# A change to a kernel

A Trainium2 kernel in raw Bass. Each change is traced through the code before it is run; then its result is given, and at the end why.

## The inputs

From the reference program:

~~~python
D_MODEL = 1024
BATCH = 1
SEQ = 256
DEPTH = 1
GRID_W = 64
CTX_LEN = 256
N_MIXERS = 2
N_CONV_LAYERS = (DEPTH + N_MIXERS - 1) // N_MIXERS
N_DELTA_LAYERS = DEPTH // N_MIXERS
CONV_WIDTH = 31
DN_HEADS = 8
DN_HEAD_DIM = D_MODEL // DN_HEADS
DN_SHORT_CONV = 5
DN_CHUNK = 64
N_DIRS = 2
DN_QKV = 3 * D_MODEL
DN_IN = 4 * D_MODEL + 2 * N_DIRS * DN_HEADS
FFN_HIDDEN = 4 * D_MODEL
EPS = 1e-6
DEPTH_2 = 2
BLOCK_Q = 128
MLA_HEADS = 6
MLA_Q_LORA = 384
MLA_KV_LORA = 256
MLA_NOPE = 64
MLA_ROPE = 32
MLA_V = 64
ROPE_THETA = 10000.0
DSA_HEADS = 5
DSA_DIM = 64
IDX_HEADS = 8
IDX_DIM = 64
DSA_TOPK = 256
SB_HEADS = 5
SB_DIM = 64
REL_BUCKETS = 32
REL_MAX_DIST = 128
D_FF = -(-8 * D_MODEL // (3 * 256)) * 256
PLE_DIM = 256
MIX_WIDTH = MLA_HEADS * MLA_V + DSA_HEADS * DSA_DIM + SB_HEADS * SB_DIM
D_IN = sum(IN_SPLITS)
_drawn_inputs = setup_inputs
def setup_inputs(seed=0):
    out = dict(first_inputs(seed))
    for name, value in second_inputs(seed + 1).items():
        if name != "x":
            out[name + "_2"] = value
    return out
def setup_inputs(seed=0):
    import zlib
    import numpy as np
    out = dict(_drawn_inputs(seed))
    spreads = {}
    factors = {'norm1_g': 5.307,
     'norm2_g': 3.363,
     'conv_b_pw1': 5.529,
     'conv_b_dw': 3.539,
     'conv_ln_g': 4.745,
     'conv_ln_b': 5.328,
     'conv_b_pw2': 4.036,
     'mla_q_norm_2': 7.229,
     'mla_kv_norm_2': 3.897,
     'ple_norm_2': 4.545}
    for name, (base, spread) in spreads.items():
        noise = np.random.default_rng([zlib.crc32(name.encode()), seed]).standard_normal(out[name].shape)
        drawn = base * np.exp(spread * noise) if base else spread * noise
        out[name] = __import__('jax').numpy.asarray(drawn.astype(out[name].dtype))
    for name, factor in factors.items():
        out[name] = (out[name] * factor).astype(out[name].dtype)
    return out
~~~

## The kernel

This version passes the check below. Parts that the changes do not touch are left out, as marked.

~~~python
from contextlib import ExitStack
import numpy as np
import concourse.bass as bass
from concourse import mybir
F32 = mybir.dt.float32
F32R = mybir.dt.float32r
BF16 = mybir.dt.bfloat16
ALU = mybir.AluOpType
ACT = mybir.ActivationFunctionType
AX = mybir.AxisListType
P = 128
D = 1024
KT = D // P
SEQ = 256
NB = SEQ // P
# ... lines 16 to 27 left out
QUARTER = D // 4
FFN1 = 4 * D
MLP_CHUNK = 512
MLP_CHUNKS = FFN1 // MLP_CHUNK
HM, NOPE, ROPE, VD = 6, 64, 32, 64
HALF = ROPE // 2
QK = NOPE + ROPE
QL, KVL = 384, 256
HD = 5
HI = 8
HS = 5
DH = 64
# ... lines 40 to 43 left out
FF_CHUNKS = DFF // FF_CHUNK
# ... lines 45 to 48 left out
SPLIT_SLOTS = 3
# ... lines 50 to 59 left out
UKV_COLS = HM * (NOPE + VD)
# ... lines 61 to 110 left out
    for layer in range(LAYERS):
# ... lines 112 to 127 left out
    at, split, plain, landed, holder = 0, 0, 0, [0] * EARLY_SLOTS, [None] * EARLY_SLOTS
# ... lines 129 to 150 left out
SUM_AT = [(6, 0)] * GROUPS + [(3, QUARTER)] + [(6, 0)] * 3
SPLIT_ROWS = (8, 9, 10, 11)
# ... lines 153 to 174 left out
def build(nc, stream, x, p_t, vectors, rows, rel, consts, dft_tables, taps, tap_bias, out):
    ctx = ExitStack()
    with ctx:
# ... lines 178 to 189 left out
        xs = sb("xs", [P, NB, D])
# ... lines 191 to 210 left out
        row_inv = sb("row_inv", [P, 12])
# ... lines 212 to 218 left out
        ps = ctx.enter_context(nc.psum_tensor("ps", [P, 8, 512], F32))
# ... lines 220 to 231 left out
        one = carve([("u", NB * D), ("yb", SEGS * CHUNK), ("wc", D), ("dft", DFT), ("sig", NB * CHUNK), ("xf", GROUP_KT * SEQ),
                     ("stage", 4 * QUARTER), ("sel", P), ("sel1", 1), ("csb", KT * 32), ("g1", D), ("g2", D),
                     ("vec", V_END), ("scale_in", 2 * KT), ("cols", 6 * KT), ("rel_row", HOT), ("stats", NB * CHUNKS * 6), ("ln", NB * 4 + 1), ("warm", 1), ("ones", P)], limit=16512 - (EARLY_SLOTS - RAW_SLOTS) * SLOT)
# ... lines 235 to 263 left out
        two = carve([("Z", 3072), ("X", 2304), ("Y", 2304), ("iqT", 4 * SEQ), ("ikT", SEQ), ("work", 3 * P),
                     ("dT", 3 * SEQ), ("dkT", SEQ), ("sT", 6 * SEQ), ("vals", NB * (SV + DH)),
                     ("mv", NB * HM * VD), ("qT", HM * SEQ), ("kT", HM * SEQ)])
# ... lines 267 to 276 left out
        pmT = [two["Y"][:, 1536:2304], two["Y"][:, 0:1536]]
        pd = [two["X"][:, 1280:1920].rearrange("p (h k) -> p h k", h=HD),
              two["X"][:, 0:1280].rearrange("p (h k) -> p h k", h=HD)]
        pdT = [two["Y"][:, 1280:1920], two["Y"][:, 0:1280]]
# ... lines 281 to 289 left out
        mv = two["mv"].rearrange("p (b h d) -> p b h d", b=NB, h=HM)
# ... lines 291 to 298 left out
        skew = nc.dram_tensor("skew", (HD, P * 3 * P), F32, kind="Internal").ap()
# ... lines 300 to 312 left out
        S = {n: sem(n) for n in names}
# ... lines 314 to 316 left out
        def block_product(eng, first, value, b, stage, n=0):
            if b == 0:
                eng.wait_ge(S[first], value)
# ... lines 320 to 322 left out
        SB_GROUPS = ((slice(0, 3), slice(5, 8)), (slice(3, 5), slice(0, 2)))
# ... lines 324 to 364 left out
        def _(sp):
            def weights(units):
                for u in units:
# ... lines 368 to 377 left out
                    src = stream[u["offset"]:u["offset"] + P * n].rearrange("(p n) -> p n", p=P)
                    sp.dma_start(raw_of(u, n), src).then_inc(landed[u["slot"]], 16)
            def row(dst, name, s):
                sp.dma_start(dst, rows[name].partition_broadcast(P)).then_inc(S[s], 16)
# ... lines 382 to 413 left out
            for head in range(HD):
                sp.dma_start(skew[head].rearrange("(p d) -> p d", p=P), rel_dram[head].partition_broadcast(P)).then_inc(S["out_skew"], 16)
            at, end = end, units_of("w1", 5)[0]["index"]
            weights(UNITS[at:end])
            sp.wait_ge(S["out_skew"], 16 * HD)
            for slot, head in enumerate(ORDER5):
                src = skew[head, P - 1:P - 1 + P * (3 * P - 1)].rearrange("(p d) -> p d", p=P)[:, 0:2 * P]
                sp.dma_start(bias[:, slot, :], src).then_inc(S["in_skew"], 16)
            at, end = end, units_of(("mla", 0))[0]["index"]
            weights(UNITS[at:end])
            for layer in range(LAYERS):
# ... lines 425 to 433 left out
                sp.wait_ge(S["mix_d"], 2 * layer + 2)
# ... lines 435 to 440 left out
            sp.dma_start(out[0:P, :], xs[:, 0, :]).then_inc(S["outs"], 16)
            for c in range(2):
                cs = slice(c * CHUNK, (c + 1) * CHUNK)
                sp.wait_ge(S["xs_ready"], xsval(LAST, 1) + c)
                sp.dma_start(out[P:2 * P, cs], xs[:, 1, cs]).then_inc(S["outs"], 16)
            sp.wait_ge(S["outs"], 48)
        @block.scalar
        def _(act):
            fed = [0]
            def feed(unit, ahead=LOOKAHEAD):
                while fed[0] < min(unit["s"] + 1 + ahead, len(SPLIT)):
                    u = SPLIT[fed[0]]
                    act.wait_ge(landed[u["slot"]], u["landed"])
# ... lines 454 to 532 left out
            for i in range(1, GROUPS):
# ... lines 534 to 536 left out
                if i == 2:
                    act.wait_ge(S["rel_ps"], 1)
                    nc.scalar.activation(rel_row, ps[0:HD, 7, 0:HOT], ACT.Copy).then_inc(S["toep_done"], 1)
# ... lines 540 to 601 left out
            for j in range(MLP_CHUNKS):
# ... lines 603 to 614 left out
                dst = xh if j == MLP_CHUNKS - 1 else gh
# ... lines 616 to 623 left out
            for layer in range(LAYERS):
# ... lines 625 to 643 left out
                nc.scalar.activation(gh[:].rearrange("p k m -> p (k m)"), ps[:, 0:3, :].rearrange("p a c -> p (a c)")[:, 0:5 * SEQ],
# ... lines 645 to 647 left out
                nc.scalar.activation(ikT, ps[:, 3, 0:SEQ], ACT.Copy).then_inc(S["ikT_done"], 1)
                nc.scalar.activation(vals, ps[:, 6:8, 0:SV + DH], ACT.Copy).then_inc(S["val_evac"], 1)
# ... lines 650 to 654 left out
                for b in range(NB):
                    nc.scalar.activation(q7[:, b, 0:HM, :].rearrange("p h d -> p (h d)").rearrange("p (a c) -> p a c", a=2),
                                         ps[:, 2 * b:2 * b + 2, 0:UQ_COLS // 2], ACT.Copy).then_inc(S["q7_done"], 1)
                act.wait_ge(S["isc_ps"], 2 * layer + 1)
                nc.scalar.activation(relu1, ps[:, 4:8, :].rearrange("p a (t q) -> p (a t) q", t=2), ACT.Relu,
                                     scale=DH ** -0.5).then_inc(S["relu_i"], 1)
                feed(last_of(("uq", layer)))
                act.wait_ge(S["isc_ps"], 2 * layer + 2)
                nc.scalar.activation(relu0, ps[:, 4:6, :].rearrange("p a (t q) -> p (a t) q", t=4), ACT.Relu,
                                     scale=DH ** -0.5).then_inc(S["relu_i"], 1)
# ... lines 665 to 668 left out
                for b in range(NB):
                    nc.scalar.activation(kfull[:, b, :, NOPE:QK], q7[:, b, HM:HM + 1, NOPE:QK].broadcast_to([P, HM, ROPE]),
# ... lines 671 to 674 left out
                nc.scalar.activation(dT[0:DH, 2, :], ps[0:DH, 7, 0:SEQ], ACT.Copy).then_inc(S["dsa_evac"], 1)
                nc.scalar.activation(dkT[DH:P, :], ps[DH:P, 7, 0:SEQ], ACT.Copy).then_inc(S["dsa_evac"], 1)
                nc.scalar.activation(dkT[0:DH, :], ps[DH:P, 7, 0:SEQ], ACT.Copy).then_inc(S["dsa_evac"], 1)
                nc.scalar.activation(sT[0:DH, 4, :], ps[0:DH, 7, SEQ:2 * SEQ], ACT.Copy, scale=DH ** -0.5).then_inc(S["dsa_evac"], 1)
                nc.scalar.activation(sT[0:DH, 5, :], ps[DH:P, 7, SEQ:2 * SEQ], ACT.Copy).then_inc(S["dsa_evac"], 1)
# ... lines 680 to 684 left out
                for i, b in enumerate((1, 0)):
                    act.wait_ge(S["m_nm"], 2 * layer + i + 1)
                    for hh in range(HM):
                        src = (ps[:, 0:3, :].rearrange("p a (t k) -> p (a t) k", t=2)[:, hh, :] if b else
                               ps[:, 3:5, :].rearrange("p a (t k) -> p (a t) k", t=4)[:, hh, :])
                        k = HM * b + hh
                        nc.scalar.activation(pm[b][:, hh, :], src, ACT.Exp, scale=QK ** -0.5, bias=neg_max[:, k:k + 1],
# ... lines 692 to 695 left out
                nc.scalar.activation(sT[:, 0:2, :], ps[:, 6, :].rearrange("p (t q) -> p t q", t=2), ACT.Copy,
                                     scale=DH ** -0.5).then_inc(S["sb_evac"], 1)
                nc.scalar.activation(sT[:, 2:4, :], ps[:, 7, :].rearrange("p (t q) -> p t q", t=2),
                                     ACT.Copy).then_inc(S["sb_evac"], 1)
                feed(last_of(("sb", layer)))
                for g, (heads, banks) in enumerate(SB_GROUPS):
                    at = len(SB_GROUPS) * layer + g + 1
                    act.wait_ge(S["s_z"], at)
                    nc.scalar.activation(sbt[:, heads, :], ps[:, banks, 0:3 * P], ACT.Softplus).then_inc(S["s_sp"], 1)
                for g, (heads, banks) in enumerate(SB_GROUPS):
                    act.wait_ge(S["s_zs"], len(SB_GROUPS) * layer + g + 1)
                    nc.scalar.activation(sbt[:, heads, :], ps[:, banks, 0:3 * P], ACT.Exp).then_inc(S["s_w"], 1)
                for i, b in enumerate((1, 0)):
                    act.wait_ge(S["d_nm"], 2 * layer + i + 1)
                    for k in range(HD):
                        c, head = HD * b + k, HD * b + ORDER5[k]
# ... lines 712 to 718 stand in the diff
                squares(n + 1, 0)
                feed(units_of(("gu", layer))[0], 0)
                high_T(t + 2, 0)
                feed(units_of(("gu", layer))[1], 0)
                squares(n + 1, 1)
                nc.scalar.activation(half_var[:, spare], pow_half[:, 0:1], ACT.Silu)
                high_T(t + 2, 1)
                for j in range(FF_CHUNKS):
                    feed(last_of(("gu", layer), j))
                    for b in range(NB):
                        k = FF_CHUNKS * layer + j
                        block_product(act, "gu_ps", k + 1, b, ("gu", layer), j)
                        if k:
# ... lines 732 to 746 left out
                    dst = xh if j == FF_CHUNKS - 1 else gh
                    for b in range(NB):
                        act.wait_ge(S["hidT_ps"], 2 * (FF_CHUNKS * layer + j) + b + 1)
                        nc.scalar.activation(dst[:, 0:2, b * P:(b + 1) * P],
# ... lines 751 to 781 left out
        def _(pool):
# ... lines 783 to 810 left out
            for layer in range(LAYERS):
# ... lines 812 to 814 left out
                nc.gpsimd.tensor_scalar(lvar[:, :, 0], lss[:, :, 0], 1.0 / QL, EPS, ALU.mult, ALU.add).then_inc(S["lora_var"], 1)
                nc.gpsimd.tensor_scalar(lvar[:, :, 1], lss[:, :, 1], 1.0 / KVL, EPS, ALU.mult, ALU.add).then_inc(S["lora_var"], 1)
# ... lines 817 to 823 left out
        def _(dve):
            fed = [0]
            def feed(unit, ahead=LOOKAHEAD):
                while fed[0] < min(unit["s"] + 1 + ahead, len(SPLIT)):
                    u = SPLIT[fed[0]]
                    n = u["kts"] * u["cols"]
                    slot = u["s"] % SPLIT_SLOTS
# ... lines 831 to 834 left out
            def edge_variance(e, b):
                if e == 0:
# ... lines 837 to 841 left out
                    nc.vector.scalar_tensor_tensor(out=half_var[:, at + 1:at + 2], in0=half_var[:, at:at + 1], scalar=EPS,
                                                   in1=half_ss[:, at + 2:at + 3], op0=ALU.mult, op1=ALU.add).then_inc(S["res_step"], 1)
# ... lines 844 to 852 left out
            def normalise(e, n, b, *pieces):
# ... lines 854 to 856 left out
                src = xs if e == 0 else h
                for cs in pieces or (slice(0, D),):
                    nc.vector.scalar_tensor_tensor(out=xs[:, b, cs], in0=src[:, b, cs], scalar=rstd[:, k:k + 1],
                                                   in1=gain[:, n % 2, cs], op0=ALU.mult, op1=ALU.mult).then_inc(S["xs_ready"], 1)
# ... lines 861 to 876 left out
            nc.vector.tensor_copy(one["sel"], one["sel1"].broadcast_to([P, P])).then_inc(S["sel_step"], 1)
            for b in range(NB):
                dve.wait_ge(S["rstd_done"], nval(0, b))
                nc.vector.tensor_scalar(xs[:, b, :], h[:, b, :], rstd[:, b:b + 1], None, ALU.mult).then_inc(S["xs_ready"], 1)
# ... lines 881 to 890 left out
            def columns(g):
                ks = slice(GROUP_KT * g, GROUP_KT * (g + 1))
                bank, at = SUM_AT[g]
                dve.wait_ge(S["col_sums"], g + 1)
                nc.vector.tensor_tensor(in_sum[:, ks], ps[:, bank, at:at + GROUP_KT], in_bias[:, ks], ALU.add).then_inc(S["sum_in"], 1)
# ... lines 896 to 898 left out
                nc.vector.tensor_tensor(in_scale[:, ks], in_sum[:, ks], vec[:, V_GAIN + ks.start:V_GAIN + ks.stop],
                                        ALU.mult).then_inc(S["cols_done"], 1)
            def group_input(i):
# ... lines 902 to 909 left out
                for k in range(GROUP_KT):
                    kk = ks.start + k
                    nc.vector.tensor_scalar(xf[:, k, :], xnT[:, kk, :], in_scale[:, kk:kk + 1], in_shift[:, kk:kk + 1],
                                            ALU.mult, ALU.add).then_inc(S["xf_done"], 1)
# ... lines 914 to 921 left out
            def gated(c):
                for b in range(NB):
                    dve.wait_ge(S["sig_done"], NB * c + b + 1)
                    nc.vector.tensor_tensor(glu[:, b, c * CHUNK:(c + 1) * CHUNK], ps[:, 4 * c + 2 * b, :], sig[:, b, :],
                                            ALU.mult).then_inc(S["glu_done"], 1)
            def filtered(c, *segments):
                for s in segments:
# ... lines 929 to 931 left out
                    nc.vector.tensor_tensor(yb[0:MODES, s, :], ps[0:MODES, 4 * c + s, :], wc[0:MODES, c * CHUNK:(c + 1) * CHUNK],
                                            ALU.mult).then_inc(S["modes_done"], 1)
# ... lines 934 to 942 left out
            def partial_sums(r):
                u = MODS[SPLIT_ROWS[r]]
                dve.wait_ge(landed[u["slot"]], u["landed"])
                w = raw_of(u, SLOT).rearrange("p (k c) -> p k c", k=KT)
                dst = stage[:, SPLIT_ROWS[r] % 4, :]
                nc.vector.tensor_scalar(dst, w[:, 0, :], vec[:, V_C:V_C + 1], None, ALU.mult).then_inc(S["partial"], 1)
# ... lines 949 to 967 left out
            for dst, c in ((ident16[:], C_ID), (masks16[:, 0, :], C_CAUSAL), (masks16[:, 1, :], C_STRICT)):
                nc.vector.tensor_copy(dst, table[:, c:c + P]).then_inc(S["masks_done"], 1)
# ... lines 970 to 977 left out
            nc.vector.scalar_tensor_tensor(out=ln_off, in0=ln_mv[:, 0, 0:1], scalar=-1.0, in1=ln_rstd[:, 0:1], op0=ALU.mult,
                                           op1=ALU.mult).then_inc(S["ln_shift"], 1)
            dve.wait_ge(S["ln_rstd"], 2)
            nc.vector.tensor_scalar(xs[:, 1, :], ps[:, 2:4, :].rearrange("p a c -> p (a c)"), ln_mv[:, 1, 0:1], ln_rstd[:, 1:2],
                                    ALU.subtract, ALU.mult).then_inc(S["xc_ready1"], 1)
# ... lines 983 to 997 left out
            def residual(b, done, value, stage, index, n):
# ... lines 999 to 1003 left out
                nc.vector.tensor_tensor(xs[:, b, :], h[:, b, :], gain[:, n % 2, :], ALU.mult).then_inc(S["xs_ready"], 1)
            dve.wait_ge(S["row_evac"], 4)
            for b in range(NB):
                for c in range(2):
# ... lines 1008 to 1013 left out
                    nc.vector.tensor_tensor(xs[:, b, cs], ps[:, at, :], one["g1"][:, cs], ALU.mult).then_inc(S["res_step"], 1)
# ... lines 1015 to 1022 left out
            for b in range(NB):
                dve.wait_ge(S["rstd_done"], nval(1, b))
                nc.vector.tensor_scalar(xs[:, b, :], h[:, b, :], rstd[:, 2 + b:3 + b], None, ALU.mult).then_inc(S["xs_ready"], 1)
# ... lines 1026 to 1040 left out
            def mlp_piece(b, c):
# ... lines 1042 to 1047 left out
                nc.vector.tensor_tensor(xs[:, b, cs], ps[:, at, :], one["g2"][:, cs], ALU.mult).then_inc(S["res_step"], 1)
                rstep[0] += 1
                dve.wait_ge(S["res_step"], rstep[0])
                nc.vector.tensor_tensor(h[:, b, cs], xs[:, b, cs], h[:, b, cs], ALU.add).then_inc(S["edge_h"], 1)
                dve.wait_ge(S["edge_h"], edge_value(0, b, c))
                dve.wait_ge(S["in_gain"], 16)
                nc.vector.tensor_tensor(xs[:, b, cs], h[:, b, cs], gain[:, 0, cs], ALU.mult).then_inc(S["edge_f"], 1)
            def gate_piece(layer, b, c):
# ... lines 1056 to 1059 left out
                nc.vector.tensor_tensor(sg[:, b, cs], sg[:, b, cs], pp[:, b, cs], ALU.mult).then_inc(S["gmul"], 1)
# ... lines 1061 to 1067 left out
            for layer in range(LAYERS):
# ... lines 1069 to 1082 left out
                if layer == 0:
                    for b in range(NB):
                        nc.vector.scalar_tensor_tensor(out=h[:, b, :], in0=h[:, b, :], scalar=rstd[:, b:b + 1], in1=gain[:, 0, :],
                                                       op0=ALU.mult, op1=ALU.mult).then_inc(S["h_ready"], 1)
# ... lines 1087 to 1090 left out
                for b in range(NB):
                    for c, (a, z) in enumerate(((0, QL), (QL, QL + KVL))):
                        nc.vector.scalar_tensor_tensor(out=cn[:, b, a:z], in0=ps[:, 2 * b + c, 0:z - a],
                                                       scalar=lrstd[:, b, c:c + 1], in1=lora_gain[:, a:z],
                                                       op0=ALU.mult, op1=ALU.mult).then_inc(S["cn_done"], 1)
                nc.vector.tensor_scalar(iw[:], ps[:, 1:4:2, KVL + ROPE:KVL + ROPE + HI], HI ** -0.5, None, ALU.mult).then_inc(S["iw_done"], 1)
                feed(last_of(("val", layer)))
                product(dve, ("val", layer))
                for c in range(2):
                    nc.vector.tensor_copy(ikd[:, :, c * DH:(c + 1) * DH], ps[:, 6:8, SV + DH:VAL_COLS]).then_inc(S["ikd_done"], 1)
# ... lines 1101 to 1108 left out
                def index_scores(b):
# ... lines 1110 to 1113 left out
                    for k in range(HI):
                        if k:
                            dve.wait_ge(S["isc_step"], istep[0])
                        head = order[k]
                        in1 = work[b] if k else (cmask if b else cmask[:, P:])
                        nc.vector.scalar_tensor_tensor(out=work[b], in0=r[:, k, :], scalar=iw[:, b, head:head + 1],
                                                       in1=in1, op0=ALU.mult, op1=ALU.add).then_inc(S["isc_step"], 1)
# ... lines 1121 to 1136 left out
                for b in range(NB):
                    src = ps[:, 2 * b:2 * b + 2, 0:UKV_COLS // 2].rearrange("p a (h d) -> p a h d", h=3)
                    nc.vector.tensor_copy(mv[:, b, :, :].rearrange("p (a h) d -> p a h d", a=2),
                                          src[:, :, :, NOPE:NOPE + VD]).then_inc(S["kv_done"], 1)
                    nc.vector.tensor_copy(kfull[:, b, :, 0:NOPE].rearrange("p (a h) d -> p a h d", a=2),
                                          src[:, :, :, 0:NOPE]).then_inc(S["kv_done"], 1)
# ... lines 1143 to 1146 left out
                co = cosines.rearrange("p b (a d) -> p b a d", a=1).broadcast_to([P, NB, 7, HALF])
                si = sines.rearrange("p b (a d) -> p b a d", a=1).broadcast_to([P, NB, 7, HALF])
                for i, (xx, cs) in enumerate(((x1, co), (x2, si), (x1, si), (x2, co))):
                    nc.vector.tensor_tensor(rt[:, i], xx, cs, ALU.mult).then_inc(S["rope_t"], 1)
# ... lines 1151 to 1161 left out
                for i, b in enumerate((1, 0)):
                    dve.wait_ge(S["m_sc"], 2 * layer + i + 1)
                    src = (ps[:, 0:3, :].rearrange("p a (t k) -> p (a t) k", t=2) if b else
                           ps[:, 3:5, :].rearrange("p a (t k) -> p (a t) k", t=4)[:, 0:HM, :])
                    nc.vector.tensor_reduce(row_max[:, HM * b:HM * (b + 1)], src, AX.X, ALU.max).then_inc(S["m_step"], 1)
                    dve.wait_ge(S["m_step"], 3 * layer + i + 1)
                    nc.vector.tensor_scalar(neg_max[:, HM * b:HM * (b + 1)], row_max[:, HM * b:HM * (b + 1)],
                                            -QK ** -0.5, None, ALU.mult).then_inc(S["m_nm"], 1)
                top_keys(2, 7)
                dve.wait_ge(S["m_pT_ps"], 2 * layer + 1)
                nc.vector.tensor_copy(pmT[1], ps[:, 0:3, :].rearrange("p a c -> p (a c)")).then_inc(S["m_pT"], 1)
                top_keys(7, TOPK // 8)
                dve.wait_ge(S["m_pT_ps"], 2 * layer + 2)
                nc.vector.tensor_copy(pmT[0], ps[:, 3:5, :].rearrange("p a c -> p (a c)")[:, 0:HM * P]).then_inc(S["m_pT"], 1)
# ... lines 1176 to 1194 stand in the diff
                def dsa_scores(i, b):
                    nk = P * (b + 1)
# ... lines 1197 to 1204 stand in the diff
                    dve.wait_ge(S["d_step"], 4 * layer + 2 * i + 1)
                    dve.wait_ge(S["sel_done"], 2 * layer + 2)
                    chosen = work[b].rearrange("p (a k) -> p a k", a=1).broadcast_to([P, HD, nk])
                    nc.vector.tensor_tensor(pd[b], pd[b], chosen, ALU.add).then_inc(S["d_step"], 1)
# ... lines 1209 to 1224 stand in the diff
                residual(0, "wo_ps", layer + 1, ("wo", layer), 0, n + 1)
                feed(units_of(("gu", layer))[0], 0)
                low_T(t + 2, 0)
                residual(1, "wo_ps", layer + 1, ("wo", layer), 0, n + 1)
                feed(units_of(("gu", layer))[1], 0)
                low_T(t + 2, 1)
                for j in range(FF_CHUNKS):
                    feed(last_of(("gu", layer), j))
                    for b in range(NB):
                        k = FF_CHUNKS * layer + j
                        dve.wait_ge(S["silu_g"], 2 * k + b + 1)
                        if j:
                            dve.wait_ge(S["hidT_ps"], 2 * (k - 1) + b + 1)
                        scale = rstd[:, 2 * ((n + 1) % 2) + b:2 * ((n + 1) % 2) + b + 1]
                        nc.vector.scalar_tensor_tensor(out=hid2[:, b, :], in0=ps[:, gate_bank(j, b), FF_CHUNK:2 * FF_CHUNK],
                                                       scalar=scale, in1=silu2[:, b, :], op0=ALU.mult,
                                                       op1=ALU.mult).then_inc(S["hid_g"], 1)
# ... lines 1242 to 1269 left out
        def _(pe):
# ... lines 1271 to 1278 left out
            def three(out, ah, al, wh, wl, start, stop, skip=False, activation_first=True):
                ins = None
                passes = ((ah, wh), (al, wh), (ah, wl))
                for i, (a, w) in enumerate(passes):
# ... lines 1283 to 1286 left out
            def token_major(units, ah, al, columns, place, done=None, opened=False, waits=None, closed=True, together=(), between=None):
# ... lines 1288 to 1313 left out
            def closing_pair(units, ah, al, finished, k_last):
                first, last = units
# ... lines 1316 to 1358 left out
            def quarters(m):
                u = MODS[m]
                pe.wait_ge(landed[u["slot"]], u["landed"])
# ... lines 1362 to 1368 left out
            def column_sums(g):
                scale_unit, shift_unit = COLUMN_UNITS[g]
                bank, first = SUM_AT[g]
# ... lines 1372 to 1382 left out
            def row_sum(r):
                v, q, m = (2, r, ROW_UNITS[r]) if r < 4 else (5, r - 4, ROW_UNITS[r])
                dst = ps[:, 3 if r < 4 else 1, 0:QUARTER]
# ... lines 1386 to 1402 left out
            def pw1_part(c, i, b, ks):
                u = units_of(("pw1", c))[i]
                n = u["kts"] * u["cols"]
                slot = u["s"] % SPLIT_SLOTS
# ... lines 1407 to 1459 left out
            for i in range(GROUPS):
# ... lines 1461 to 1470 left out
                if i == 1:
                    pe.wait_ge(S["in_rel"], 32)
                    nc.tensor.matmul(ps[0:HD, 7, 0:HOT], rb, hot, start=True, stop=True).then_inc(S["rel_ps"], 1)
# ... lines 1474 to 1610 left out
            for layer in range(LAYERS):
# ... lines 1612 to 1699 left out
                for hh in range(HM):
                    for b in range(NB):
                        at = hh * SEQ + b * P
                        ins = nc.tensor.transpose(ps[0:QK, at // 512, at % 512:at % 512 + P], q7[:, b, hh, :], ident)
# ... lines 1704 to 1706 left out
                for hh in range(HM):
                    for b in range(NB):
                        at = hh * SEQ + b * P
                        ins = nc.tensor.transpose(ps[0:QK, 3 + at // 512, at % 512:at % 512 + P], kfull[:, b, hh, :], ident)
# ... lines 1711 to 1717 left out
                for b in (1, 0):
                    nk = P * (b + 1)
                    for hh in range(HM):
                        at = hh * nk
                        bank = (0 if b else 3) + at // 512
                        nc.tensor.matmul(ps[:, bank, at % 512:at % 512 + nk], qT[0:QK, hh, b * P:(b + 1) * P], kT[0:QK, hh, 0:nk],
                                         start=True, stop=False, skip_group_check=True)
                        at += nk - P
                        ins = nc.tensor.matmul(ps[:, bank, at % 512:at % 512 + P], ident16[:], masks16[:, 0, :],
# ... lines 1727 to 1729 left out
                pe.wait_ge(S["m_exp"], 2 * HM * layer + HM)
                for hh in range(HM):
                    for k in range(2):
                        at = (2 * hh + k) * P
                        ins = nc.tensor.transpose(ps[:, at // 512, at % 512:at % 512 + P], pm[1][:, hh, k * P:(k + 1) * P], ident)
                ins.then_inc(S["m_pT_ps"], 1)
                rows_of = [(slice(0, DH), 0, 2), (slice(DH, P), 0, 2), (slice(0, DH), 1, 3), (slice(DH, P), 1, 3),
                           (slice(0, DH), 4, 5)]
                def group_heads(g):
                    heads, banks = SB_GROUPS[g]
                    return [(hh, banks.start + hh - heads.start) for hh in range(heads.start, heads.stop)]
                def logits(g):
                    heads = group_heads(g)
                    for pair in (heads[0:2], heads[2:]):
                        for hh, bank in pair:
                            r, tq, tk = rows_of[hh]
                            nc.tensor.matmul(ps[:, bank, 0:2 * P], sT[r, tk, 0:P], sT[r, tq, :], start=True, stop=False,
                                             skip_group_check=True)
                        for hh, bank in pair:
                            r, tq, tk = rows_of[hh]
                            nc.tensor.matmul(ps[:, bank, 2 * P:3 * P], sT[r, tk, P:2 * P], sT[r, tq, P:2 * P], start=False,
                                             stop=False, skip_group_check=True)
                    for hh, bank in heads:
                        for c in (0, 2):
                            ins = nc.tensor.matmul(ps[:, bank, c * P:(c + 1) * P], ident16[:], masks16[:, 1, :], start=False,
                                                   stop=True, skip_group_check=True)
                    ins.then_inc(S["s_z"], 1)
                def logit_sums(g):
                    pe.wait_ge(S["s_sp"], len(SB_GROUPS) * layer + g + 1)
                    for hh, bank in group_heads(g):
                        for dst, w, src in ((slice(0, 2 * P), tri, slice(0, 2 * P)), (slice(P, 2 * P), neg_ones[:], slice(2 * P, 3 * P)),
                                            (slice(2 * P, 3 * P), tri, slice(2 * P, 3 * P))):
                            ins = nc.tensor.matmul(ps[:, bank, dst], w, sbt[:, hh, src], start=False, stop=True,
                                                   skip_group_check=True)
                    ins.then_inc(S["s_zs"], 1)
                pe.wait_ge(S["sb_evac"], 2 * (layer + 1))
                logits(0)
                pe.wait_ge(S["m_exp"], 2 * HM * (layer + 1))
                for hh in range(HM):
                    at = hh * P
                    ins = nc.tensor.transpose(ps[:, 3 + at // 512, at % 512:at % 512 + P], pm[0][:, hh, :], ident)
# ... lines 1771 to 1803 stand in the diff
                        else:
                            ins = nc.tensor.matmul(o, sbt[:, hh, 0:P], sv[:, 0, hh * DH:(hh + 1) * DH], start=True, stop=True)
                    ins.then_inc(S["s_o"], 1)
                def sparse_T(b):
                    nkt = b + 1
                    pe.wait_ge(S["d_exp"], 2 * HD * layer + (HD if b else 2 * HD))
# ... lines 1810 to 1845 stand in the diff
                        transposes_T(t + 2, 0)
                token_major(units_of(("wo", layer)), xh, xl, halves, lambda b, i: ps[:, 2 * b + i, :],
                            done=lambda ins: ins.then_inc(S["wo_ps"], 1), waits=xT(t + 1), together=(1, 3), between=mid_wo)
                def hidden_T(j):
                    k_ = FF_CHUNKS * layer + j
                    for b in range(NB):
                        pe.wait_ge(S["hid_g"], 2 * k_ + b + 1)
                        if j:
                            pe.wait_ge(S["gl_done"], glv + 1 + 2 * (j - 1) + b + 1)
                        for k in range(2):
                            ins = nc.tensor.transpose(ps[:, 6 + b, k * P:(k + 1) * P], hid2[:, b, k * P:(k + 1) * P], ident)
                        ins.then_inc(S["hidT_ps"], 1)
                def embedding(b):
# ... lines 1859 to 1863 left out
                    for k in range(2):
                        for i, c in enumerate(halves):
# ... lines 1866 to 1871 left out
                def dn_product(j):
# ... lines 1873 to 1877 left out
                    for b in range(NB):
# ... lines 1879 to 1881 left out
                        for k in range(u["kts"]):
                            for i, c in enumerate(halves):
# ... lines 1884 to 1894 left out
                for j in range(FF_CHUNKS):
# ... lines 1896 to 1902 left out
                    token_major(units_of(("gu", layer), j), xh, xl, [slice(0, 512)], lambda b, i, j=j: ps[:, gate_bank(j, b), :],
                                done=lambda ins: ins.then_inc(S["gu_ps"], 1), waits=waits, together=(2,) if j < 2 else (),
                                between=(second_T, first_hidden, None)[min(j, 2)])
# ... lines 1906 to 1951 left out
def constants():
# ... lines 1953 to 1958 left out
    inv = np.float32(10000.0) ** (-np.arange(HALF, dtype=np.float32) / np.float32(HALF))
    ang = np.arange(SEQ, dtype=np.float32)[:, None] * inv[None, :]
    for tab, at in ((np.cos(ang), C_COS), (np.sin(ang), C_SIN)):
# ... lines 1962 to 1974 left out
    for v, src in enumerate(order):
# ... lines 1976 to 1986 left out
    for layer in range(LAYERS):
        w = g("w_in_2")[layer]
        at = np.cumsum([0, QL, KVL, ROPE, HD * DH, DH, DH, HI * DH, DH, HI, HS * DH, HS * DH, HS * DH])
# ... lines 1990 to 2041 left out
~~~

## The check

Each version is built for the chip and then run in the instruction-level simulator with its race detector on. The run must end, and the outputs must be finite and agree with the reference within bounds. A version can fail by a data race, a semaphore race, a deadlock, NaN or inf, wrong values, a read of memory that it has not written, or a refusal by the build. The simulator fills memory that was never written with NaN and refuses most reads of bytes that still belong to an earlier tile.

## Change 1, to the kernel above

~~~diff
--- before.py
+++ after.py
@@ -712,7 +712,7 @@
                         nc.scalar.activation(pd[b][:, k, :], pd[b][:, k, :], ACT.Exp, bias=neg_max[:, c:c + 1],
                                              accum_out=row_sum[:, head:head + 1]).then_inc(S["d_exp"], 1)
                 act.wait_ge(S["d_pT_ps"], 2 * layer + 2)
-                nc.scalar.activation(pdT[0], ps[:, 5:7, :].rearrange("p a c -> p (a c)")[:, 0:HD * P],
+                nc.scalar.activation(pdT[0], ps[:, 0:2, :].rearrange("p a c -> p (a c)")[:, 0:HD * P],
                                      ACT.Copy).then_inc(S["d_pT0"], 1)
                 high_T(t + 1)
                 feed(last_of(("wo", layer)), 0)
@@ -1176,19 +1176,6 @@
                 dve.wait_ge(S["m_exp"], 2 * HM * (layer + 1))
                 nc.vector.reciprocal(row_inv[:], row_sum[:]).then_inc(S["m_step"], 1)
                 dve.wait_ge(S["m_step"], 3 * layer + 3)
-                def mix_out(name, o, banks, at, heads, inv, between=None):
-                    for i, b in enumerate((1, 0)):
-                        if i and between:
-                            between()
-                        dve.wait_ge(S[o], 2 * layer + i + 1)
-                        dst = xs[:, b, at:at + heads * DH].rearrange("p (h d) -> p h d", h=heads)
-                        src = ps[:, banks[b], 0:heads * DH].rearrange("p (h d) -> p h d", h=heads)
-                        if inv is None:
-                            nc.vector.tensor_copy(dst, src).then_inc(S[name], 1)
-                        else:
-                            r = row_inv[:, heads * b:heads * (b + 1)].rearrange("p (h a) -> p h a", a=1)
-                            nc.vector.tensor_tensor(dst, src, r.broadcast_to([P, heads, DH]), ALU.mult).then_inc(S[name], 1)
-                mix_out("mix_m", "m_o", [3, 2], 0, HM, True)
                 for b in (1, 0):
                     dve.wait_ge(S["topk_step"], tstep[0] - (1 if b else 0))
                     nc.vector.tensor_scalar(work[b], work[b], 0.5 * TAKEN, NEG, ALU.is_gt, ALU.mult).then_inc(S["sel_done"], 1)
@@ -1197,8 +1184,8 @@
                     if layer == 0 and i == 0:
                         dve.wait_ge(S["in_skew"], 16 * HD)
                     dve.wait_ge(S["d_sc"], 2 * layer + i + 1)
-                    bank = 2 if b else 5
-                    src = ps[:, bank:bank + 3, :].rearrange("p a (t k) -> p (a t) k", t=2)[:, 0:HD, 0:nk]
+                    src = (ps[:, 2:5, :].rearrange("p a (t k) -> p (a t) k", t=2) if b else
+                           ps[:, 0:2, :].rearrange("p a (t k) -> p (a t) k", t=4))[:, 0:HD, :]
                     bs = bias[:, :, 0:2 * P] if b else bias[:, :, P:2 * P]
                     nc.vector.scalar_tensor_tensor(out=pd[b], in0=src, scalar=DH ** -0.5, in1=bs, op0=ALU.mult,
                                                    op1=ALU.add).then_inc(S["d_step"], 1)
@@ -1209,16 +1196,28 @@
                     dve.wait_ge(S["d_step"], 4 * layer + 2 * i + 2)
                     nc.vector.tensor_reduce(neg_max[:, HD * b:HD * (b + 1)], pd[b], AX.X, ALU.max,
                                             negate=True).then_inc(S["d_nm"], 1)
+                def mix_out(name, o, i, b, bank, first, at, heads, inv):
+                    dve.wait_ge(S[o], 2 * layer + i + 1)
+                    dst = xs[:, b, at:at + heads * DH].rearrange("p (h d) -> p h d", h=heads)
+                    src = ps[:, bank, first:first + heads * DH].rearrange("p (h d) -> p h d", h=heads)
+                    if inv:
+                        r = row_inv[:, heads * b:heads * (b + 1)].rearrange("p (h a) -> p h a", a=1)
+                        nc.vector.tensor_tensor(dst, src, r.broadcast_to([P, heads, DH]), ALU.mult).then_inc(S[name], 1)
+                    else:
+                        nc.vector.tensor_copy(dst, src).then_inc(S[name], 1)
                 dsa_scores(0, 1)
+                mix_out("mix_m", "m_o", 0, 0, 6, 0, 0, HM, True)
                 dsa_scores(1, 0)
-                def sparse_copy():
-                    dve.wait_ge(S["d_pT_ps"], 2 * layer + 1)
-                    nc.vector.tensor_copy(pdT[1], ps[:, 2:5, :].rearrange("p a c -> p (a c)")[:, 0:2 * HD * P]).then_inc(S["d_pT1"], 1)
-                mix_out("mix_s", "s_o", [1, 0], (HM + HD) * DH, HS, None, between=sparse_copy)
+                mix_out("mix_m", "m_o", 1, 1, 5, 0, 0, HM, True)
+                mix_out("mix_s", "s_o", 0, 1, 7, 0, (HM + HD) * DH, HS, False)
+                dve.wait_ge(S["d_pT_ps"], 2 * layer + 1)
+                nc.vector.tensor_copy(pdT[1], ps[:, 2:5, :].rearrange("p a c -> p (a c)")[:, 0:2 * HD * P]).then_inc(S["d_pT1"], 1)
+                mix_out("mix_s", "s_o", 1, 0, 1, P, (HM + HD) * DH, HS, False)
                 dve.wait_ge(S["d_exp"], 2 * HD * (layer + 1))
                 nc.vector.reciprocal(row_inv[:, 0:2 * HD], row_sum[:, 0:2 * HD]).then_inc(S["d_inv"], 1)
                 dve.wait_ge(S["d_inv"], layer + 1)
-                mix_out("mix_d", "d_o", [2, 7], HM * DH, HD, True)
+                mix_out("mix_d", "d_o", 0, 0, 3, 0, HM * DH, HD, True)
+                mix_out("mix_d", "d_o", 1, 1, 2, 0, HM * DH, HD, True)
                 feed(last_of(("wo", layer)), -2)
                 low_T(t + 1)
                 feed(last_of(("wo", layer)), 0)
@@ -1771,33 +1770,34 @@
                 ins.then_inc(S["m_pT_ps"], 1)
                 pe.wait_ge(S["m_pT"], 2 * layer + 1)
                 logits(1)
-                v = pmT[1].rearrange("p (h k q) -> p h k q", h=HM, k=2)
-                for hh in range(HM):
-                    for k in range(2):
-                        ins = nc.tensor.matmul(ps[:, 2, hh * VD:(hh + 1) * VD], v[:, hh, k, :], mv[:, k, hh, :],
-                                               start=k == 0, stop=k == 1)
-                ins.then_inc(S["m_o"], 1)
-                pe.wait_ge(S["m_pT"], 2 * layer + 2)
-                for hh in range(HM):
-                    ins = nc.tensor.matmul(ps[:, 3, hh * VD:(hh + 1) * VD], pmT[0][:, hh * P:(hh + 1) * P], mv[:, 0, hh, :],
-                                           start=True, stop=True)
-                ins.then_inc(S["m_o"], 1)
                 def dsa_logits(b):
                     nk = P * (b + 1)
                     for slot, head in enumerate(ORDER5):
                         r = slice(DH * (head % 2), DH * (head % 2) + DH)
-                        ins = nc.tensor.matmul(ps[:, (2 if b else 5) + slot // 2, (slot % 2) * SEQ:(slot % 2) * SEQ + nk],
+                        at = slot * nk
+                        ins = nc.tensor.matmul(ps[:, (2 if b else 0) + at // 512, at % 512:at % 512 + nk],
                                                dT[r, head // 2, b * P:(b + 1) * P], dkT[r, 0:nk], start=True, stop=True)
                     ins.then_inc(S["d_sc"], 1)
-                pe.wait_ge(S["mix_m"], 2 * layer + 2)
+                def latent_values(b):
+                    v = pmT[b].rearrange("p (h k q) -> p h k q", h=HM, k=b + 1)
+                    for hh in range(HM):
+                        for k in range(b + 1):
+                            ins = nc.tensor.matmul(ps[:, 5 if b else 6, hh * VD:(hh + 1) * VD], v[:, hh, k, :], mv[:, k, hh, :],
+                                                   start=k == 0, stop=k == b)
+                    ins.then_inc(S["m_o"], 1)
+                pe.wait_ge(S["m_pT"], 2 * layer + 2)
                 dsa_logits(1)
                 logit_sums(0)
                 logit_sums(1)
                 pe.wait_ge(S["s_w"], len(SB_GROUPS) * layer + 1)
+                latent_values(0)
+                pe.wait_ge(S["s_w"], len(SB_GROUPS) * (layer + 1))
                 dsa_logits(0)
+                latent_values(1)
                 def stick_values(b):
                     for hh in range(HS):
-                        o = ps[:, 1 - b, hh * DH:(hh + 1) * DH]
+                        bank, at = (7, hh * DH) if b else (1, P + hh * DH)
+                        o = ps[:, bank, at:at + DH]
                         if b:
                             nc.tensor.matmul(o, sbt[:, hh, P:2 * P], sv[:, 0, hh * DH:(hh + 1) * DH], start=True, stop=False)
                             ins = nc.tensor.matmul(o, sbt[:, hh, 2 * P:3 * P], sv[:, 1, hh * DH:(hh + 1) * DH], start=False, stop=True)
@@ -1810,36 +1810,37 @@
                     for slot in range(HD):
                         for k in range(nkt):
                             at = (nkt * slot + k) * P
-                            ins = nc.tensor.transpose(ps[:, (2 if b else 5) + at // 512, at % 512:at % 512 + P],
+                            ins = nc.tensor.transpose(ps[:, (2 if b else 0) + at // 512, at % 512:at % 512 + P],
                                                       pd[b][:, slot, k * P:(k + 1) * P], ident)
                     ins.then_inc(S["d_pT_ps"], 1)
                 def sparse_values(b):
                     nkt = b + 1
-                    pe.wait_ge(S["d_pT1"] if b else S["d_pT0"], layer + 1)
                     for slot, head in enumerate(ORDER5):
-                        o = ps[:, 7 if b else 2, head * DH:(head + 1) * DH]
+                        o = ps[:, 2 if b else 3, head * DH:(head + 1) * DH]
                         for k in range(nkt):
                             at = (nkt * slot + k) * P
                             ins = nc.tensor.matmul(o, pdT[b][:, at:at + P], dv[:, k, :], start=k == 0, stop=k == nkt - 1)
                     ins.then_inc(S["d_o"], 1)
-                pe.wait_ge(S["s_w"], len(SB_GROUPS) * (layer + 1))
-                stick_values(1)
-                sparse_T(1)
-                stick_values(0)
-                sparse_T(0)
-                sparse_values(1)
-                sparse_values(0)
                 def mixed_T(b, first, last):
                     for k in range(first, last):
                         ins = nc.tensor.transpose(ps[:, 4 + 2 * b + k // 4, (k % 4) * P:(k % 4 + 1) * P],
                                                   xs[:, b, k * P:(k + 1) * P], ident)
                         if k % 4 == 3:
                             ins.then_inc(S["xT_ps"], 1)
+                stick_values(1)
+                sparse_T(1)
+                stick_values(0)
+                sparse_T(0)
+                pe.wait_ge(S["mix_m"], 2 * layer + 2)
+                mixed_T(1, 0, HM * VD // P)
+                pe.wait_ge(S["d_pT1"], layer + 1)
+                mixed_T(0, 0, HM * VD // P)
+                pe.wait_ge(S["d_pT0"], layer + 1)
+                sparse_values(0)
+                sparse_values(1)
+                pe.wait_ge(S["mix_s"], 2 * layer + 2)
                 for b in range(NB):
-                    mixed_T(b, 0, HM * VD // P)
-                pe.wait_ge(S["mix_s"], 2 * layer + 2)
-                pe.wait_ge(S["mix_d"], 2 * layer + 2)
-                for b in range(NB):
+                    pe.wait_ge(S["mix_d"], 2 * layer + b + 1)
                     mixed_T(b, HM * VD // P, KT)
                 def mid_wo(u, b):
                     if u["part"] == 3 and b == 1:
~~~

### Trace

1. The hunks, in order.
- ScalarE: the copy into `pdT[0]` reads banks 0:2 instead of 5:7.
- VectorE: the old `mix_out` and the early `mix_m` call go.
- VectorE: `dsa_scores(1, 0)` reads banks 0:2 with `t=4`.
- VectorE: a per-block `mix_out`. `mix_m` reads banks 6 and 5, `mix_s` bank 7 and bank 1 from column 128, `mix_d` banks 3 and 2.
- TensorE: the value matmuls become `latent_values`, in banks 6 and 5. `dsa_logits` packs at `slot * nk`, block 0 in banks 0 and 1. The `mix_m` wait is replaced by `m_pT >= 2`. `stick_values` writes bank 7 and bank 1 from column 128.
- TensorE: `sparse_T(0)` goes to banks 0 and 1, `sparse_values` to banks 3 and 2. The first `mixed_T` calls move earlier and `mix_d` is awaited per block.

2. TensorE order, layer 0, with P = 128, HM = 6, HD = HS = 5:
- `logits(1)`: banks 0, 1.
- `m_pT >= 2`, `dsa_logits(1)`: banks 2, 2, 3, 3, 4 (`d_sc` = 1).
- `logit_sums(0)`: banks 5 to 7; `logit_sums(1)`: banks 0, 1.
- `s_w >= 1`, `latent_values(0)`: bank 6 (`m_o` = 1).
- `s_w >= 2`, `dsa_logits(0)` (`d_sc` = 2), `latent_values(1)`: bank 5 (`m_o` = 2).
- `stick_values(1)`: bank 7 (`s_o` = 1).
- `d_exp >= 5`, `sparse_T(1)`: banks 2 to 4.
- `stick_values(0)`: bank 1 (`s_o` = 2).
- `d_exp >= 10`, `sparse_T(0)`.
- `mix_m >= 2`, `mixed_T(1, 0, 3)`: bank 6; `d_pT1`, `mixed_T(0, 0, 3)`: bank 4.
- `d_pT0`, `sparse_values(0)`: bank 3; `sparse_values(1)`: bank 2.

3. Waits that left with the old blocks. `dsa_logits(1)` overwrites banks 2 to 4, last read by the `pmT[1]` and `pmT[0]` copies, and `m_pT >= 2` follows both. `latent_values(0)` writes bank 6 after the group 0 Exp through `s_w >= 1`. `dsa_logits(0)` follows the group 1 Exp through `s_w >= 2`.

4. Is ScalarE's Exp into `pd` or the VectorE write of `pd` ordered after TensorE's reads of `pm`? The `pm` transposes precede `d_sc` = 1 on TensorE, and `dsa_scores` waits on `d_sc`. Closed by that wait.

5. `row_inv` is read by `mix_m` later than before; `row_sum` is overwritten by the `d_exp` activations. The reciprocal is complete at `dve.wait_ge(S["m_step"], 3 * layer + 3)`, before `d_nm` is raised. The second reciprocal overwrites `row_inv[:, 0:10]` after `d_exp >= 10`. The last `mix_m` reads only columns 6 to 11 and the first 0 to 5, with several waits between. This is write-after-read on one engine, and not the first concern.

6. `dsa_logits(0)` by hand, `nk` = 128. `ORDER5` is left out; the row range is `DH * (head % 2)`.
- slot 0: bank 0, columns 0 to 127; slot 1: 128 to 255; slot 2: 256 to 383; slot 3: 384 to 511; slot 4: bank 1, columns 0 to 127.
- The reader `ps[:, 0:2, :]` with `t=4` takes tiles 0 to 4, shape [128, 5, 128], which matches `pd[0]`.
- Before the change the banks held slot pairs (0, 1), (2, 3), (4). Heads 0 to 4 have three even and two odd members, so any four of them contain both parities.
- Bank 0 therefore now takes matmuls whose operands start at partition 0 and matmuls whose operands start at partition 64, each 64 rows, all writing 128 partitions, back to back with no semaphore.

7. Does that matter? The Trainium skill, "TensorE: Matmul & The Clock Gate", says the row tile follows the operands' start partition and that matmuls in distinct row groups run concurrently. The Trainium skill, "PSUM — Partial Sum Buffer", says two TensorE writes from different row tiles into one bank and quadrant collide and software must separate them. The old pairing allows an order such as two even, two odd, one even, one parity per bank; that value is not printed, but the four-in-a-bank count does not depend on it. At some point among slots 0 to 3 the parity flips between neighbours in bank 0. This is a bank conflict with nothing ordering it.

8. Bank 1 next. Reader: `scalar_tensor_tensor(out=pd[b], in0=src, ...)` in `dsa_scores(1, 0)`, after `d_sc >= 2`, reading bank 1 columns 0 to 127. Writer: `stick_values(0)`, bank 1 columns 128 to 191 for hh = 0 up to 384 to 447 for hh = 4. The columns are disjoint, the bank and quadrants are the same. What orders them? The last TensorE wait before the write is `d_exp >= 5` in `sparse_T(1)`. That count comes from ScalarE after `d_nm >= 1`, raised by `dsa_scores(0, 1)`, which precedes the read in question. The first TensorE wait that covers the read is `d_exp >= 10`, through `d_nm` = 2, and that wait stands after `stick_values(0)`. No wait is printed at the head of `stick_values`. In the other direction the read waits on `d_sc`, not `s_o`. The same PSUM page says a different address in one bank and quadrant still collides. A second unordered pair.

9. Bank 1 again. `mix_out("mix_s", "s_o", 1, 0, 1, P, ...)` reads columns 128 to 447 after `s_o >= 2`. `sparse_T(0)` writes slot 4 at `at` = 512, bank 1 columns 0 to 127, after `d_exp >= 10` only; `mix_s >= 2` is awaited much later. ScalarE's `pdT[0]` copy then reads the same bank after `d_pT_ps >= 2`, also unordered with that VectorE read. Two more same-bank pairs.

10. Remaining banks. `mixed_T(1, 0, 3)` overwrites bank 6 after `mix_m >= 2`, which also supplies `xs[:, 1, 0:384]`. Bank 4 is freed by `d_pT1`, which also frees banks 2 and 3 for `sparse_values`. The final `mixed_T(0, 3, 8)` writes banks 4 and 5, `mixed_T(1, 3, 8)` banks 6 and 7, after `mix_s >= 2` and `mix_d >= 1`, then 2. The new `mix_d` order is block 0, then 1, matching `d_o` and those waits. The `m_o` order 0, then 1, matches too. `mixed_T(1, 0, 3)` raises no `xT_ps`, so its counts keep their order.

11. Cycles. VectorE's `m_o >= 1` needs only `s_w >= 1` on TensorE; `d_exp >= 10` needs `dsa_scores(1, 0)`, which needs `d_sc` = 2, issued earlier. `mix_m >= 2`, `d_pT1` and `d_pT0` all depend on earlier TensorE work. No cycle appears.

12. Weighing. Shapes, counts and data placement agree, so values would be right if banks did not collide. The first fault met is the mixed row tiles in bank 0 in `dsa_logits(0)`, present on every schedule. After it come the unordered accesses to bank 1 from `stick_values(0)` against the VectorE score read, then those of step 9. All are PSUM bank conflicts, so the run is expected to fail as a data race, unless the detector judges only by overlapping bytes.

Verdict before the run: it fails with a data race (chance of passing: 14 in 100).

### Result

The version failed with a data race.

~~~text
PsumBankConflict: PSUM bank conflict (core 0): PE WRITE(ps) and the earlier PE WRITE(ps) both use PSUM bank 0, partitions 0-31, and nothing orders them: the earlier instruction is PE instruction #2400 and engine PE is only synchronized with PE instructions through #2392. PSUM collision: two Tensor Engine matmuls from different row tiles (stationary operands at SBUF partitions 0 and 64, tiling mode 64x128) write the same PSUM bank quadrant (partitions 0-127 and 0-127) without ordering. The PE array runs different row tiles of one tiling mode concurrently; on trn2 this is NRT error 1004 (PSUM_COLLISION) at 4 or more fp32 columns per matmul and silently wrong sums at 1-2 columns.
Prior Instruction I-5879 :  PE Matmult out=[dt.float32@ps_set+128:[[4096, 128], [1, 128]]] in=[dt.float32@scratch_set+10112:[[16512, 64], [1, 128]], dt.float32@scratch_set+9600:[[16512, 64], [1, 128]]] start_tensor_calc=True stop_tensor_calc=True tile_size=(64, 128) tile_position=(0, 0) 
Current Instruction I-5880 :  PE Matmult out=[dt.float32@ps_set+256:[[4096, 128], [1, 128]]] in=[dt.float32@scratch_set+1066880:[[16512, 64], [1, 128]], dt.float32@scratch_set+1066112:[[16512, 64], [1, 128]]] start_tensor_calc=True stop_tensor_calc=True tile_size=(64, 128) tile_position=(64, 0) 
~~~

## Trying a fix

Steps 6 and 7: earlier #2400, I-5879, is slot 1 (`ps`+128, partition 0); I-5880 is slot 2 (+256, partition 64). #2392 closes `logit_sums(1)`. One completion wait must separate them. Steps 8 and 9 also hold: bank 1 must lose `stick_values(0)`; bank 6 frees at `mix_m`.

~~~diff
--- before.py
+++ after.py
@@ -1184,5 +1184,5 @@
                     if layer == 0 and i == 0:
                         dve.wait_ge(S["in_skew"], 16 * HD)
-                    dve.wait_ge(S["d_sc"], 2 * layer + i + 1)
+                    dve.wait_ge(S["d_sc"], 3 * layer + 2 * i + 1)
                     src = (ps[:, 2:5, :].rearrange("p a (t k) -> p (a t) k", t=2) if b else
                            ps[:, 0:2, :].rearrange("p a (t k) -> p (a t) k", t=4))[:, 0:HD, :]
@@ -1213,5 +1213,5 @@
                 dve.wait_ge(S["d_pT_ps"], 2 * layer + 1)
                 nc.vector.tensor_copy(pdT[1], ps[:, 2:5, :].rearrange("p a c -> p (a c)")[:, 0:2 * HD * P]).then_inc(S["d_pT1"], 1)
-                mix_out("mix_s", "s_o", 1, 0, 1, P, (HM + HD) * DH, HS, False)
+                mix_out("mix_s", "s_o", 1, 0, 6, 0, (HM + HD) * DH, HS, False)
                 dve.wait_ge(S["d_exp"], 2 * HD * (layer + 1))
                 nc.vector.reciprocal(row_inv[:, 0:2 * HD], row_sum[:, 0:2 * HD]).then_inc(S["d_inv"], 1)
@@ -1778,4 +1778,7 @@
                         ins = nc.tensor.matmul(ps[:, (2 if b else 0) + at // 512, at % 512:at % 512 + nk],
                                                dT[r, head // 2, b * P:(b + 1) * P], dkT[r, 0:nk], start=True, stop=True)
+                        if b == 0 and slot == 1:
+                            ins.then_inc(S["d_sc"], 1)
+                            pe.wait_ge(S["d_sc"], 3 * layer + 2)
                     ins.then_inc(S["d_sc"], 1)
                 def latent_values(b):
@@ -1797,5 +1800,5 @@
                 def stick_values(b):
                     for hh in range(HS):
-                        bank, at = (7, hh * DH) if b else (1, P + hh * DH)
+                        bank, at = (7 if b else 6), hh * DH
                         o = ps[:, bank, at:at + DH]
                         if b:
@@ -1830,7 +1833,9 @@
                 stick_values(1)
                 sparse_T(1)
+                pe.wait_ge(S["mix_m"], 2 * layer + 1)
                 stick_values(0)
                 sparse_T(0)
                 pe.wait_ge(S["mix_m"], 2 * layer + 2)
+                pe.wait_ge(S["mix_s"], 2 * layer + 2)
                 mixed_T(1, 0, HM * VD // P)
                 pe.wait_ge(S["d_pT1"], layer + 1)
@@ -1839,5 +1844,4 @@
                 sparse_values(0)
                 sparse_values(1)
-                pe.wait_ge(S["mix_s"], 2 * layer + 2)
                 for b in range(NB):
                     pe.wait_ge(S["mix_d"], 2 * layer + b + 1)
~~~

The wait after slot 1 orders both even matmuls before the odd pair in bank 0; slot 4 is alone in bank 1. `d_sc` now rises three times a layer, and VectorE waits for 1 and 3. `stick_values(0)` takes bank 6 after the first `mix_m`, and `mixed_T(1, ...)` reuses it after `mix_s`. No cycle appears. The main risks are an unprinted user of `d_sc` and a hidden ordering fault elsewhere in the change. Chance of passing: 84 in 100.

The patched version failed with a data race.

~~~text
RaceCondition: Single-core race (core 0)
WRITE(row_inv) without proper synchronization with prior op READ(row_inv) which is DVE instruction #304, but this WRITE is only synchronized with DVE instructions through #303.
Prior Instruction I-2473 : DVE TensorTensor wait:S[m_o]>=2 out=[dt.float32@xs_set+1024:[[2048, 128], [1, 384]]] in=[dt.float32@ps_set+2560:[[4096, 128], [1, 384]], dt.float32@row_inv_set+6:[[12, 128], [1, 6], [0, 64]]] op=AluOpType.mult  update:S[mix_m]++1
Current Instruction I-2481 : DVE Reciprocal wait:S[d_exp]>=10 out=[dt.float32@row_inv_set:[[12, 128], [1, 10]]] in=[dt.float32@row_sum_set:[[12, 128], [1, 10]]]  update:S[d_inv]++1
~~~

### A second try, on top of the first

The run no longer reports the first fault, the bank 0 collision; another fault of the change, which it hid, now shows. Prior I-2473, DVE #304, is the second `mix_m`: it reads `row_inv` from column 6, six columns, so 6 to 11. Current I-2481 is the second reciprocal, writing columns 0 to 9; columns 6 to 9 overlap. Its `d_exp >= 10` descends from the second `d_nm`, raised by the reduce that stands just before that `mix_m`, hence #303. Moving `mix_m` behind `dsa_scores(1, 0)` took it outside that cover; step 5 saw this write-after-read but set it aside. VectorE must see its own `mix_m` reach `2 * layer + 2` before the write. The first `mix_m` precedes #303 and is covered; the `mix_d` reads use `row_inv` only after `d_inv`.

~~~diff
--- before.py
+++ after.py
@@ -1215,4 +1215,5 @@
                 mix_out("mix_s", "s_o", 1, 0, 6, 0, (HM + HD) * DH, HS, False)
                 dve.wait_ge(S["d_exp"], 2 * HD * (layer + 1))
+                dve.wait_ge(S["mix_m"], 2 * layer + 2)
                 nc.vector.reciprocal(row_inv[:, 0:2 * HD], row_sum[:, 0:2 * HD]).then_inc(S["d_inv"], 1)
                 dve.wait_ge(S["d_inv"], layer + 1)
~~~

Two `mix_m` increments per layer are both raised by VectorE before this wait, so the count is reached and no cycle can form. The reciprocal is then ordered after both reads of `row_inv`. Later increments belong to the next layer and follow the wait. What remains is another fault further on, in the handover to the `wo` product or in the second layer, where left-out lines read the transposed banks. Chance of passing: 85 in 100.

The patched version passed the check.

The run confirms that the `mix_m` wait ends the `row_inv` race and that the whole patch passes; it was not run on a chip. The added `d_sc` wait cures the bank 0 fault and keeps the packed layout, but takes away the overlap of slots 1 and 2. That one wait is enough rests on the left-out `ORDER5`: the message shows the start partitions of slots 1 and 2 only, and the clean run bears out that slot 0 goes with slot 1 and slot 3 with slot 2. The move of `stick_values(0)` to bank 6 was not tested alone. `mix_s >= 2` now also holds back both `sparse_values`; `mixed_T(1, 0, HM * VD // P)` could stand after them.

## Why change 1 failed

The deciding rule stands in the message and in the Trainium skill, "PSUM — Partial Sum Buffer": different row tiles may not write one bank and quadrant at once, and software must separate them. Before the change, `slot // 2` put the two matmuls in neighbouring banks. A chip would be harmed: at 128 columns per matmul, that page gives error 1004.

The second rule: the detector wants a wait or an explicit drain even between a read and a later overlapping write on one engine, here VectorE. Before the change, TensorE's `pe.wait_ge(S["mix_m"], 2 * layer + 2)` stood ahead of `dsa_logits`, so `d_exp` descended from both reads. Here the added wait satisfies the detector: VectorE's queue is strict FIFO and two `mix_s` instructions and the `pdT[1]` copy stand between the read and the write, so nothing shown says that a chip would go wrong on this pair.

The trace in hindsight. The verdict was right. Steps 6 and 7 decided it: four of five heads in one bank must mix parities, whatever the left-out `ORDER5` holds. The message settles step 12's doubt for this pair: the detector judges it by bank and quadrant, not by bytes.

Step 5 set the `row_inv` overwrite aside as "not the first concern" without closing it; the first try's run failed on exactly that pair, and the patched version adds the wait. The bank 1 pairs of steps 8 and 9 were never reached, because the first run stopped in bank 0 and both tries had already moved `stick_values(0)` to bank 6.

To carry over. When a change repacks matmul outputs more densely into PSUM banks, list for each bank the start partition of each matmul's operands: 64-row matmuls of one tiling mode from partitions 0 and 64 must not write the same bank and quadrant without a wait or an explicit drain between them, even at disjoint columns. When it also moves a read later, check which wait still covers the next write of those bytes, on the same engine too.
